# A change to a kernel

A Trainium2 kernel in Tile. Each change is traced through the code before it is run; then its result is given, and at the end why.

## The inputs

From the reference program:

~~~python
D_MODEL = 1024
BATCH = 1
SEQ = 512
DEPTH = 2
GRID_W = 64
CTX_LEN = 256
HEAD_DIM = 64
N_Q_HEADS = 8
N_KV_HEADS = 2
Q_PER_KV = N_Q_HEADS // N_KV_HEADS
ATTN_WIDTH = N_Q_HEADS * HEAD_DIM
KV_WIDTH = N_KV_HEADS * HEAD_DIM
WINDOW = 128
BLOCK = 128
ROPE_BASE = 10000.0
POOL_WINDOWS = (2, 4, 8, 16)
POOL_GROUP = 64
POOL_WIDTH = POOL_GROUP * len(POOL_WINDOWS)
CONV_WIDTH = 256
CONV_K = 31
N_BRANCH = 3
SPLIT_POOL = POOL_WIDTH
SPLIT_Q = SPLIT_POOL + ATTN_WIDTH
SPLIT_K = SPLIT_Q + KV_WIDTH
SPLIT_V = SPLIT_K + KV_WIDTH
SPLIT_CONV = SPLIT_V + 2 * CONV_WIDTH
IN_WIDTH = SPLIT_CONV + N_BRANCH * D_MODEL
D_FF = 4 * D_MODEL
ALPHA = (2 * DEPTH) ** 0.25
BETA = (8 * DEPTH) ** -0.25
LN_EPS = 1e-5
NEG = -1e30
kernel_name = "hybrid_pool_swa_conformer_deepnorm_dit"
_drawn_inputs = setup_inputs
def setup_inputs(seed: int = 0) -> dict:
    key = jax.random.key(seed)
    ks = jax.random.split(key, 32)
    f = jnp.float32
    D = D_MODEL
    def nrm(k, shape, s):
        return jax.random.normal(k, shape, f) * s
    return {
        "x": nrm(ks[0], (BATCH, SEQ, D), 1.0),
        "c": nrm(ks[1], (BATCH, D), 1.0),
        "ctx": nrm(ks[2], (BATCH, CTX_LEN, D), 1.0),
        "c_ctx": nrm(ks[3], (D,), 1.0),
        "w_mod": nrm(ks[4], (DEPTH, D, 6 * D), 0.5 * D ** -0.5),
        "b_mod": nrm(ks[5], (DEPTH, 6 * D), 0.02),
        "w_in": nrm(ks[6], (DEPTH, D, IN_WIDTH), D ** -0.5),
        "b_in": nrm(ks[7], (DEPTH, IN_WIDTH), 0.02),
        "pool_w": nrm(ks[8], (DEPTH, len(POOL_WINDOWS), POOL_GROUP, POOL_GROUP), POOL_GROUP ** -0.5),
        "pool_scale": 1.0 + nrm(ks[9], (DEPTH, POOL_WIDTH), 0.02),
        "w_pool_out": nrm(ks[10], (DEPTH, POOL_WIDTH, D), POOL_WIDTH ** -0.5),
        "attn_sink": nrm(ks[11], (DEPTH, N_Q_HEADS), 0.5),
        "w_attn_out": nrm(ks[12], (DEPTH, ATTN_WIDTH, D), ATTN_WIDTH ** -0.5),
        "conv_w": nrm(ks[13], (DEPTH, CONV_K, CONV_WIDTH), CONV_K ** -0.5),
        "conv_b": nrm(ks[14], (DEPTH, CONV_WIDTH), 0.02),
        "conv_ln_g": 1.0 + nrm(ks[15], (DEPTH, CONV_WIDTH), 0.02),
        "conv_ln_b": nrm(ks[16], (DEPTH, CONV_WIDTH), 0.02),
        "w_conv_out": nrm(ks[17], (DEPTH, CONV_WIDTH, D), CONV_WIDTH ** -0.5),
        "w_out": nrm(ks[18], (DEPTH, D, D), BETA * D ** -0.5),
        "ln1_g": 1.0 + nrm(ks[19], (DEPTH, D), 0.02),
        "ln1_b": nrm(ks[20], (DEPTH, D), 0.02),
        "w_mlp1": nrm(ks[21], (DEPTH, D, D_FF), D ** -0.5),
        "b_mlp1": nrm(ks[22], (DEPTH, D_FF), 0.02),
        "w_mlp2": nrm(ks[23], (DEPTH, D_FF, D), BETA * D_FF ** -0.5),
        "b_mlp2": nrm(ks[24], (DEPTH, D), 0.02),
        "ln2_g": 1.0 + nrm(ks[25], (DEPTH, D), 0.02),
        "ln2_b": nrm(ks[26], (DEPTH, D), 0.02),
    }
def setup_inputs(seed=0):
    import zlib
    import numpy as np
    out = dict(_drawn_inputs(seed))
    spreads = {}
    factors = {'ctx': 8.0,
     'c_ctx': 4.197,
     'b_mod': 3.352,
     'b_in': 8.0,
     'pool_scale': 8.0,
     'attn_sink': 8.0,
     'w_attn_out': 2.76,
     'conv_b': 8.0,
     'conv_ln_g': 8.0,
     'conv_ln_b': 8.0,
     'b_mlp1': 8.0,
     'b_mlp2': 8.0}
    for name, (base, spread) in spreads.items():
        noise = np.random.default_rng([zlib.crc32(name.encode()), seed]).standard_normal(out[name].shape)
        drawn = base * np.exp(spread * noise) if base else spread * noise
        out[name] = __import__('jax').numpy.asarray(drawn.astype(out[name].dtype))
    for name, factor in factors.items():
        out[name] = (out[name] * factor).astype(out[name].dtype)
    return out
~~~

## The kernel

This version passes the check below. Parts that the changes do not touch are left out, as marked.

~~~python
import heapq
from contextlib import ExitStack
import numpy as np
import concourse.bass as bass
import concourse.tile as tile
from concourse import mybir
from concourse._compat import with_exitstack
F32 = mybir.dt.float32
F32R = mybir.dt.float32r
AF = mybir.ActivationFunctionType
ALU = mybir.AluOpType
AX = mybir.AxisListType
PSUM = bass.MemoryType.PSUM
DRAM = bass.MemoryType.DRAM
P = 128
D = 1024
KD = D // P
TL, TC = 512, 256
TA = TL + TC
DEPTH = 2
NH, NKV, HD = 8, 2, 64
SCALE = HD ** -0.5
ALPHA = (2 * DEPTH) ** 0.25
EPS = 1e-5
NEG = -1e30
CK = 31
HALO = CK // 2
PADP = 8
RW = TL + 2 * PADP
RB = 5
NIN = 36
NF = 32
GRP = 4
NGRP = NF // GRP
NRING = 7
W_S = 3500
W_S3 = 12000
W_PT = 5000
W_CN = 10000
W_PV = 1800
NEXTRA = (4, 6)
W_CHAIN = ((51000, 33000, 45000, 45000, 45000, 45000),
           (30000, 42000, 30000, 30000),
           (35000, 35000, 35000, 35000, 80000, 60000))
ON_I0 = "G"
ON_I1 = "GV"
W_MOD = 13000
NST = 3
XTB = 6
WMB = 10
E_A = 100
E_B = 30
W_PP = 2800
W_PC = 0
MODV = (0, 2)
POST = 3
TAIL = 0
TAIL3 = 3
ON_L = "GV"
ON_C = "G"
MODVC = ()
W_VAL = 9000
EV_MOD = 3500
W_CONV0 = 145000
W_CONV1 = 118000
T_POOL, T_Q, T_K, T_V, T_A, T_B, T_G = 0, 2, 6, 7, 8, 10, 12
T_PRE = (T_A, T_B, T_A + 1, T_B + 1, T_POOL)
POOL_W = (2, 4, 8, 16)
SHUF = [(i + 16) % 32 for i in range(32)]
@with_exitstack
def backbone(ctx: ExitStack, tc: tile.TileContext, I: dict, out: bass.AP):
    nc = tc.nc
    V, S, G, T = nc.vector, nc.scalar, nc.gpsimd, nc.tensor
    cst = ctx.enter_context(tc.tile_pool(name="cst", bufs=1))
    ab = ctx.enter_context(tc.tile_pool(name="ab", bufs=1))
    dram = ctx.enter_context(tc.tile_pool(name="dram", bufs=1, space=DRAM))
    psa = ctx.enter_context(tc.tile_pool(name="psa", bufs=2, space=PSUM))
    cnt = {"n": 0}
    def uid(s):
        cnt["n"] += 1
        return f"{s}_{cnt['n']}"
    def bank(pool=None):
        return (pool or psa).tile([P, 512], F32, tag="ps", name=uid("ps"))
    def load(pool, ap, tag, **kw):
        t = pool.tile(list(ap.shape), F32, tag=tag, name=uid(tag), **kw)
        nc.sync.dma_start(out=t, in_=ap)
        return t
    ident = load(cst, I["ident"], "ident")
    idr = cst.tile([P, P], F32R, tag="idr", name="idr")
    V.tensor_copy(idr, ident)
    mhalf = cst.tile([P, 8], F32, tag="mhalf", name="mhalf")
    V.memset(mhalf, -0.5)
    unit = cst.tile([P, 2, 32], F32, tag="unit", name="unit")
# ... lines 94 to 96 left out
    sc = cst.tile([P, KD, 32], F32, tag="sc", name="sc")
    AB = [
        [ab.tile([P, KD, TA], F32R, tag=f"{n}{h}", name=f"act{n}{h}") for h in "hl"]
        for n in "ab"
    ]
    wp = ctx.enter_context(tc.tile_pool(name="wp", bufs=NRING))
    ring = {"n": 0, "lo": 0, "extra": None, "size": NRING, "on": "GGV", "early": 0}
    def raw():
        return wp.tile([P, 512], F32, tag="raw", name=uid("raw"), bufs=5)
    def weight_unit(ap):
        with tc.high_priority(ring["early"]):
            return weight_parts(ap)
    def weight_parts(ap):
        r = raw()
        nc.sync.dma_start(out=r, in_=ap)
        pool = wp if ring["n"] % ring["size"] < NRING else ring["extra"]
        ring["n"] += 1
        wh = pool.tile([P, 512], F32R, tag="wh", name=uid("wh"))
        wl = pool.tile([P, 512], F32R, tag="wl", name=uid("wl"))
        S.copy(wh, r)
        ring["lo"] += 1
        e = V if ring["on"][ring["lo"] % len(ring["on"])] == "V" else G
        e.tensor_tensor(out=wl, in0=r, in1=wh[:].bitcast(F32), op=ALU.subtract)
        return wh, wl
    def weight_a(ap):
        u = [weight_unit(ap[:, c:c + 512]) for c in range(0, ap.shape[1], 512)]
        def at(hl, k):
            return u[k // 4][hl][:, (k % 4) * P:(k % 4 + 1) * P]
        return at
    def mm_a_steps(w, x, ks, outs, w0=0, start=True, stop=True):
        for ps, sl in outs:
            for n, k in enumerate(ks):
                first, last = n == 0, n == len(ks) - 1
                for hl, xi in ((0, 0), (0, 1), (1, 0)):
                    T.matmul(ps, w(hl, w0 + n), x[xi][:, k, sl],
                             start=(start and first and hl == 0 and xi == 0),
                             stop=(stop and last and hl == 1))
                yield 3 * (sl.stop - sl.start)
    def mm_b_steps(ps, x, k0, n, tsl, w, cs=slice(0, 512)):
        for k in range(n):
            wh, wl = w[k][0][:, cs], w[k][1][:, cs]
            T.matmul(ps, x[0][:, k0 + k, tsl], wh, start=(k == 0), stop=False)
            T.matmul(ps, x[0][:, k0 + k, tsl], wl, start=False, stop=False)
            T.matmul(ps, x[1][:, k0 + k, tsl], wh, start=False, stop=(k == n - 1))
            yield 3 * (cs.stop - cs.start)
    modT = {}
    grow = {}
    def mod_steps(i, s, c0, n, chunk, psum=None, ps=None, row=None):
        q = n // 4
        ps = bank(psum) if ps is None else ps
        for k in range(KD):
            for j in range(4):
                if j == 0 or (j * q) % w.shape[-1] == 0:
                    w = chunk()
                    c = c0 + j * q
                    nc.sync.dma_start(out=w, in_=I["wmod"][i, s, k, :, c:c + w.shape[-1]])
                o = (j * q) % w.shape[-1]
                T.matmul(ps[32 * j:32 * j + 32, :q], sc[:, k, :], w[:, o:o + q],
                         start=(k == 0), stop=(k == KD - 1))
                if w.shape[-1] == q and j < 3:
                    yield
            yield
        mod_finish(i, s, c0, n, ps, row)
        yield
    def mod_sums_steps(i, s, chunk, psum):
        rows = 2 if i == 0 or s < 2 else 1
        acc = [chunk() for _ in range(rows)]
        for k in range(KD):
            w = chunk()
            nc.sync.dma_start(out=w, in_=I["wmod"][i, s, k])
            for r in range(rows):
                for h in range(2):
                    o, x = (t[:, h * 512:(h + 1) * 512] for t in (acc[r], w))
                    if k == 0:
                        V.tensor_scalar(out=o, in0=x, scalar1=sc[:, k, r:r + 1], scalar2=None, op0=ALU.mult)
                    else:
                        V.scalar_tensor_tensor(out=o, in0=x, scalar=sc[:, k, r:r + 1], in1=o,
                                               op0=ALU.mult, op1=ALU.add)
            yield
        ps = bank(psum)
        for r in range(rows):
            for j in range(4):
                T.matmul(ps[32 * j:32 * j + 32, :256], unit[:, r, :], acc[r][:, j * 256:(j + 1) * 256],
                         start=(r == 0), stop=(r == rows - 1))
        yield
        mod_finish(i, s, 0, D, ps, None)
        yield
    def mod_finish(i, s, c0, n, ps, row):
        q = n // 4
        if row is None:
            row = cst.tile([P, 256], F32, tag="row", name=uid("row"))
            nc.sync.dma_start(out=row, in_=I["bmod"][i, s])
        V.tensor_add(row, ps[:, :q], row)
        if s in (2, 5):
            V.tensor_scalar(out=row, in0=row, scalar1=(0.5 if s == 2 else 1.0) / ALPHA, scalar2=None,
                            op0=ALU.mult)
            d = dram.tile([2, D], F32, tag=f"g{i}{s}", name=uid("gd"))
            for j in range(4):
                nc.sync.dma_start(out=d[:, j * q:(j + 1) * q], in_=row[32 * j:32 * j + 2, :])
            grow[i, s] = d
        else:
# ... lines 198 to 200 left out
            if (i, s) not in modT:
                modT[i, s] = cst.tile([P, 2, KD], F32, tag=f"mT{i % 2}{s}", name=uid("mT"))
# ... lines 203 to 208 left out
    LS, CS = slice(0, TL), slice(TL, TA)
    def split(hi, lo, src, eh, el):
        if eh is S:
            S.copy(hi, src)
        else:
            eh.tensor_copy(hi, src)
        el.tensor_tensor(out=lo, in0=src, in1=hi.bitcast(F32), op=ALU.subtract)
    def stats(pool, n):
        return pool.tile([P, n, 6], F32, tag=f"st{n}", name=uid("st"), bufs=8 if n < 4 else 1)
    def ln_finish(pool, st, eps=EPS):
        mv = pool.tile([P, 2], F32, tag="mv", name=uid("mv"), bufs=6)
        V.bn_aggr(mv, st)
        rs = pool.tile([P, 3], F32, tag="rs", name=uid("rs"), bufs=6)
        V.tensor_scalar(out=rs[:, 0:1], in0=mv[:, 1:2], scalar1=eps, scalar2=None, op0=ALU.add)
        G.tensor_tensor(out=rs[:, 1:2], in0=rs[:, 0:1], in1=mhalf[:, 0:1], op=ALU.pow)
        V.scalar_tensor_tensor(out=rs[:, 2:3], in0=mv[:, 0:1], scalar=-1.0, in1=rs[:, 1:2],
                               op0=ALU.mult, op1=ALU.mult)
        return mv[:, 0:1], rs[:, 1:2], rs[:, 2:3]
    def ln_stats(pool, xt):
        st = stats(pool, 2)
        for h in range(2):
            V.bn_stats(st[:, h, :], xt[:, h * 512:(h + 1) * 512])
        return ln_finish(pool, st)
    def normalise(h, xt, nt, ln):
        mu, rs, nmr = ln
        if h == 0:
            V.tensor_scalar(out=nt, in0=xt, scalar1=mu, scalar2=rs, op0=ALU.subtract, op1=ALU.mult)
        else:
            S.activation(nt, xt, AF.Identity, bias=nmr, scale=rs)
    def modulate(pool, h, nt, i, s, st, dst, tt, onv):
        sh, scl = modT[i, s][:, st, :], modT[i, s + 1][:, st, :]
        ps = bank()
        for k in range(4):
            T.transpose(ps[:, k * P:(k + 1) * P], nt[:, k * P:(k + 1) * P], ident)
        hf = pool.tile([P, 4, P], F32, tag="hf", name=uid("hf"), bufs=2)
        for k in range(4):
# ... lines 245 to 249 left out
            else:
                S.activation(hf[:, k, :], src, AF.Identity, bias=sh[:, kk:kk + 1],
                             scale=scl[:, kk:kk + 1])
        sl = (slice(None), slice(4 * h, 4 * h + 4), slice(tt * P, (tt + 1) * P))
        split(dst[0][sl], dst[1][sl], hf[:, :, :], S, G)
    def glu(pool, scratch, j, ps_a, ps_b, b_in, st):
        n = TL if st == 0 else TC
        sg = scratch("sgb")
        S.activation(sg[:, :n], ps_b, AF.Sigmoid, bias=b_in[:, T_B + j:T_B + j + 1])
        gl = pool.tile([P, n + 2 * HALO], F32, tag=f"gl{st}", name=uid("gl"), bufs=2)
        G.memset(gl[:, 0:HALO], 0.0)
        G.memset(gl[:, HALO + n:], 0.0)
        mid = gl[:, HALO:HALO + n]
        S.activation(mid, ps_a, AF.Identity, bias=b_in[:, T_A + j:T_A + j + 1])
        G.tensor_tensor(out=mid, in0=mid, in1=sg[:, :n], op=ALU.mult)
        return gl
    def conv(pool, psum, cvec, gls, st):
        n = TL if st == 0 else TC
        ps = psum.tile([P, 1024], F32, tag="S", name=uid("cp"))
        accs = []
        for j in range(2):
            gl, run = gls[j, st], ps[:, j * 512:j * 512 + n]
            acc = pool.tile([P, n], F32, tag=f"ca{st}", name=uid("ca"), bufs=2)
            V.tensor_scalar(out=run, in0=gl[:, 0:n], scalar1=cvec[:, j, 0:1], scalar2=cvec[:, j, 31:32],
                            op0=ALU.mult, op1=ALU.add)
            for k in range(1, CK):
                V.scalar_tensor_tensor(out=run if k < CK - 1 else acc, in0=gl[:, k:k + n],
                                       scalar=cvec[:, j, k:k + 1], in1=run, op0=ALU.mult, op1=ALU.add)
            accs.append(acc)
        return accs
    def conv_norm(pool, scratch, cvec, accs, st, dst):
        n = TL if st == 0 else TC
        base = 0 if st == 0 else TL
        for b0 in range(0, n, 256):
            pt, pb = bank(), bank()
            for q in range(2):
                for j in range(2):
# ... lines 287 to 289 left out
            for q in range(2):
                x = pt[:, q * 256:(q + 1) * 256]
                sb = stats(pool, 1)
                V.bn_stats(sb[:, 0, :], x)
                mu, rs, _ = ln_finish(pool, sb)
                V.tensor_scalar(out=nt[:, q * 256:(q + 1) * 256], in0=x, scalar1=mu, scalar2=rs,
                                op0=ALU.subtract, op1=ALU.mult)
# ... lines 297 to 301 left out
            for j in range(2):
                g, b = cvec[:, j, 32:33], cvec[:, j, 33:34]
                y = scratch("cy")[:, :256]
                V.tensor_scalar(out=y, in0=pb[:, j * 256:(j + 1) * 256], scalar1=g, scalar2=b,
                                op0=ALU.mult, op1=ALU.add)
                sg = scratch("cs")[:, :256]
                S.activation(sg, y, AF.Sigmoid)
                V.tensor_mul(y, y, sg)
                sl = (slice(None), 2 + j, slice(base + b0, base + b0 + 256))
                split(dst[0][sl], dst[1][sl], y[:, :], V, G)
            yield 2000
    def pool_branch(scratch, j, ps, b_in, inv, st, dst):
# ... lines 314 to 339 left out
        for h in range(2):
            lvl = 2 * j + 1 + h
            r = slice(64 * h, 64 * h + 64)
            t = s[lvl]
            V.scalar_tensor_tensor(out=d[r, :], in0=t[r, PADP:PADP + n], scalar=1.0 / (1 << lvl),
# ... lines 345 to 348 left out
        sl = (slice(None), 4 + j, slice(base, base + n))
        split(dst[0][sl], dst[1][sl], d[:, :], V, G)
    def rope(sh, qf, cs):
        V.stream_shuffle(out=sh, in_=qf[:, LS], mask=SHUF)
        G.tensor_tensor(out=sh, in0=sh, in1=cs[:, 1, :], op=ALU.mult)
        V.tensor_mul(qf[:, LS], qf[:, LS], cs[:, 0, :])
        V.tensor_add(qf[:, LS], qf[:, LS], sh)
    def softmax_pv(pp, pss, g, Pt, vtiles, negm, sums, V_, sink, dst, qsl):
        es = pp.tile([P, 4], F32, tag="es", name=uid("es"), bufs=2)
# ... lines 358 to 368 left out
        def transposes(ns):
            big = pss.tile([P, 1024], F32, tag="S", name=uid("pt"))
            for n in ns:
                pt = big[:, (n % 2) * 512:(n % 2 + 1) * 512]
                for a in range(4):
                    T.transpose(pt[:, a * P:(a + 1) * P], Pt[a][:, n * P:(n + 1) * P], ident)
                pts.append(pt)
# ... lines 376 to 378 left out
        for n0 in range(0, nt, 2):
# ... lines 380 to 382 left out
            for n in ns:
                ph = pp.tile([P, 512], F32R, tag="pth", name=uid("pth"), bufs=2)
                pl = pp.tile([P, 512], F32R, tag="ptl", name=uid("ptl"), bufs=2)
# ... lines 386 to 394 left out
        t1 = pp.tile([P, 512], F32R, tag="pth", name=uid("pth"), bufs=2)[0:64, :].bitcast(F32)
        t1 = t1.rearrange("p (a q) -> p a q", a=4)
        S.copy(t1, po[64:128, :].rearrange("p (a q) -> p a q", a=4))
        ot = pp.tile([P, 2, P], F32, tag="ot", name=uid("ot"), bufs=1)
# ... lines 399 to 401 left out
        sl = (slice(None), slice(4 + 2 * g, 6 + 2 * g), qsl)
        split(dst[0][sl], dst[1][sl], ot[:, :, :], V, G)
    def attn_ctx(pp, pss, g, nb, Q, KH, KL, V_, nsink, sink, dst):
        qsl = slice(TL + nb * P, TL + (nb + 1) * P)
        s = pss.tile([P, 1024], F32, tag="S", name=uid("S"))
# ... lines 407 to 410 left out
        negm = pp.tile([P, 4], F32, tag="ngm", name=uid("ngm"), bufs=3)
        mx = pp.tile([P, 4], F32, tag="mx", name=uid("mx"), bufs=3)
        V.tensor_reduce(out=mx, in_=s.rearrange("p (a k) -> p a k", a=4), axis=AX.X, op=ALU.max)
        V.scalar_tensor_tensor(out=negm, in0=mx, scalar=-SCALE, in1=nsink[:, 4 * g:4 * g + 4],
                               op0=ALU.mult, op1=ALU.min)
        sums = pp.tile([P, 4], F32, tag="sums", name=uid("sums"), bufs=3)
        Pt = []
        for a in range(4):
            p = pp.tile([P, 640], F32, tag="P", name=uid("P"), bufs=8)
# ... lines 420 to 424 left out
    def attn_lat(pp, pss, g, n, Q, KH, KL, V_, nsink, sink, dst, masks):
# ... lines 426 to 430 left out
        negm = pp.tile([P, 4], F32, tag="ngm", name=uid("ngm"), bufs=3)
        mx = pp.tile([P, 4], F32, tag="mx", name=uid("mx"), bufs=3)
        sums = pp.tile([P, 4], F32, tag="sums", name=uid("sums"), bufs=3)
        Pt = []
        for a in range(4):
            s = pss.tile([P, 1024], F32, tag="S", name=uid("S"))
# ... lines 437 to 451 left out
            p = pp.tile([P, 640], F32, tag="P", name=uid("P"), bufs=8)
# ... lines 453 to 460 left out
    def tick(cols):
        pe["t"] += cols
        while pe["due"] and pe["due"][0][0] <= pe["t"]:
            drain(heapq.heappop(pe["due"])[2])
        if pe["pace"] is not None and pe["t"] >= pe["next"]:
            pe["next"] = pe["t"] + pe["every"]
            next(pe["pace"], None)
    def drain(steps):
        for cols in steps:
            tick(cols)
    def later(cols, steps):
        pe["n"] += 1
        heapq.heappush(pe["due"], (pe["t"] + cols, pe["n"], steps))
    def flush():
        while pe["due"]:
            drain(heapq.heappop(pe["due"])[2])
    def ready(left):
        while len(pe["due"]) > left:
            drain(heapq.heappop(pe["due"])[2])
    def pace(steps, every, start=0):
        pe["pace"], pe["every"], pe["next"] = steps, every, pe["t"] + start
    consts = {}
    def fetch(i):
        consts[i] = [load(cst, I[n] if n == "inv" else I[n][i], n)
                     for n in ("b_in", "cvec", "inv", "psc", "sink")]
    def w_phase(i, A, B, has_ctx, pre, todo):
        outs_all = [(0, LS), (1, CS)] if has_ctx else [(0, LS)]
        LC = [sl for _, sl in outs_all]
        W = TA if has_ctx else TL
        with ExitStack() as ph:
            sm = ph.enter_context(tc.tile_pool(name=f"smW{i}", bufs=1, reuse_waits="tile"))
# ... lines 492 to 494 left out
            nsink = sm.tile([P, NH], F32, tag="nsink", name=uid("nsink"))
            V.tensor_scalar(out=nsink, in0=sink, scalar1=-1.0, scalar2=None, op0=ALU.mult)
            bg = sm.tile([P, 3 * KD], F32, tag="bg", name=uid("bg"))
            V.tensor_scalar(out=bg, in0=b_in[:, T_G:], scalar1=0.5, scalar2=None, op0=ALU.mult)
            mg = ph.enter_context(tc.tile_pool(name=f"mg{i}", bufs=4 if todo else 6, reuse_waits="tile"))
            sgd = [dram.tile([P, W], F32, tag=f"sg{i}{m}", name=uid("sgd")) for m in range(KD)]
            mfd = [dram.tile([P, W], F32, tag=f"mf{i}{m}", name=uid("mfd")) for m in range(KD)]
            mix = ph.enter_context(ExitStack())
            kv = mix.enter_context(tc.tile_pool(name=f"kv{i}", bufs=1, reuse_waits="tile"))
            t12 = mix.enter_context(ExitStack())
            cp = t12.enter_context(tc.tile_pool(name=f"cp{i}", bufs=1, side="right", reuse_waits="tile"))
            def scratch(name):
                return cp.tile([P, RW], F32, tag="t", name=uid(name), bufs=RB)
# ... lines 508 to 512 left out
            psg = ph.enter_context(tc.tile_pool(name=f"psg{i}", bufs=2, space=PSUM, reuse_waits="tile"))
            pss = mix.enter_context(tc.tile_pool(name=f"pss{i}", bufs=2, space=PSUM, reuse_waits="tile"))
            if todo:
                pace((x for s in todo[:1] for x in mod_steps(i, s, 0, D, lambda: mg.tile(
                    [P, W], F32, tag="sg", name=uid("wm"))[:, :512])), 10000, 20000)
            def proj(t, sls):
                w = weight_a(I["win"][i, t])
                o = [(bank(psg)[:, :sl.stop - sl.start], sl) for sl in sls]
                drain(mm_a_steps(w, A, range(KD), o))
                return [x[0] for x in o]
            pend = []
            def gate_steps(m, b, w2=None, ks=(), done=None):
                t = KD * b + m
                w = weight_a(I["win"][i, T_G + t])
                g = mg.tile([P, W], F32, tag="sg", name=uid("sg"))
# ... lines 528 to 536 left out
                return g
            def piece(w, ks, w0, g, o, done):
                while ks[0] not in mixed:
                    yield None
                yield from branch_steps(w, ks, w0, g, [o], psg)
                if done:
                    done(g)
            def branch_steps(w, ks, w0, g, outs, pool):
                for _, sl in outs:
                    ps = bank(pool)[:, :sl.stop - sl.start]
                    yield from mm_a_steps(w, B, ks, [(ps, sl)], w0)
                    V.scalar_tensor_tensor(out=g[:, sl], in0=g[:, sl], scalar=1.0, in1=ps,
                                           op0=ALU.add, op1=ALU.mult)
# ... lines 550 to 554 left out
                def merge(m, e):
                    G.tensor_tensor(out=d[m], in0=d[m], in1=e, op=ALU.add)
                    nc.sync.dma_start(out=mfd[m], in_=d.pop(m))
# ... lines 558 to 565 left out
            def weight_half(m):
                w = weight_unit(I["wbr"][i, m][:, 0:4 * P])
                return lambda hl, k: w[hl][:, k * P:(k + 1) * P]
            mixed = set()
            other = gated_steps()
            def cover(cols):
                while cols > 0:
                    c = next(other, None)
                    if c is None:
                        return
                    tick(c)
                    cols -= c
            cs = load(kv, I["cs"], "cs")
            masks = kv.tile([P, 2, P], F32R, tag="masks", name=uid("masks"))
            KH = [kv.tile([P, TA], F32R, tag=f"kh{g}", name=uid("kh")) for g in range(NKV)]
            KL = [kv.tile([P, TA], F32R, tag=f"kl{g}", name=uid("kl")) for g in range(NKV)]
            V_ = kv.tile([P, 6, NKV, P], F32R, tag="V", name=uid("V"))
            def evac(ps, t):
                qf = kv.tile([P, TA], F32, tag="qf", name=uid("qf"))
                for st, p_ in enumerate(ps):
                    sl = (LS, CS)[st]
                    S.activation(qf[:, sl], p_, AF.Identity, bias=b_in[:, t:t + 1])
                return qf
            def query(Q, g, jj, temp):
                t = T_Q + 2 * g + jj
                qf = evac(proj(t, LC), t)
                rope(temp, qf, cs)
                for par in range(2):
                    r = slice(64 * par, 64 * par + 64)
                    ro = slice(64 - 64 * par, 128 - 64 * par)
                    q = Q[2 * jj + par]
                    S.copy(q[r, :W], qf[r, :W])
                    V.tensor_tensor(out=q[ro, :W], in0=qf[r, :W], in1=q[r, :W].bitcast(F32),
                                    op=ALU.subtract)
# ... lines 600 to 610 left out
            def values():
                pt = pss.tile([P, 1024], F32, tag="S", name=uid("vt"))
                for t in range(6):
                    T.transpose(pt[:, t * P:(t + 1) * P], vf[:, t * P:(t + 1) * P], ident)
                src = pt[:, :6 * P].rearrange("p (t g d) -> p t g d", t=6, g=NKV)
                for g in range(NKV):
                    for t in (slice(0, 4), slice(4, 6)):
                        vh, vl = (V_[:, t, g, c:c + 64] for c in (0, 64))
                        S.copy(vh, src[:, t, g, :])
                        V.tensor_tensor(out=vl, in0=src[:, t, g, :], in1=vh.bitcast(F32), op=ALU.subtract)
                yield 0
# ... lines 622 to 631 left out
            Q = [kv.tile([P, W], F32R, tag=f"q{a}", name=uid("q")) for a in range(4)]
# ... lines 633 to 637 left out
            def pool_products():
                for j in range(2):
                    pw = scratch("pw")[:, :P]
                    nc.sync.dma_start(out=pw, in_=I["poolw"][i, j])
                    pwh = cp.tile([P, P], F32R, tag="pwh", name=uid("pwh"))
                    pwl = cp.tile([P, P], F32R, tag="pwl", name=uid("pwl"))
# ... lines 644 to 668 left out
            pp = mix.enter_context(tc.tile_pool(name=f"pp{i}", bufs=1, side="right", reuse_waits="tile"))
            if todo:
                for _ in pe["pace"]:
                    pass
                pace((x for s in todo[1:] for x in mod_steps(i, s, 0, D, lambda: pp.tile(
                    [P, 256], F32, tag="wm", name=uid("wm"), bufs=3))), EV_MOD)
            def items():
                for g in range(NKV):
                    if g:
                        Q[:] = [kv.tile([P, W], F32R, tag=f"q{a}", name=uid("q")) for a in range(4)]
                        for jj in range(2):
                            query(Q, g, jj, pp.tile([P, TL], F32, tag="rt", name=uid("rt"), bufs=1))
                    for n in range(4):
                        yield attn_lat(pp, pss, g, n, Q, KH, KL, V_, nsink, sink, B, masks)
                        if has_ctx and n % 2:
                            yield attn_ctx(pp, pss, g, n // 2, Q, KH, KL, V_, nsink, sink, B)
            queue, flight = items(), {"n": 0, "scores": False, "busy": False, "products": None, "held": []}
            def launch():
                while flight["n"] < 2 and not flight["scores"] and not flight["busy"]:
                    flight["busy"] = True
                    x = next(queue, None)
                    flight["busy"] = False
                    if x is None:
                        return
                    flight["n"] += 1
                    flight["scores"] = True
                    later(0, block_steps(x))
            def block_steps(x):
                r = next(x, 0)
                if r is None:
                    flight["scores"] = False
                    later(0, block_steps(x))
                    launch()
# ... lines 702 to 707 left out
                elif r[0] == "products":
                    if flight["products"]:
                        flight["held"].append(resume(x))
                    else:
                        yield from resume(x)
# ... lines 713 to 715 left out
            def resume(x):
                flight["products"] = x
                yield from block_steps(x)
            launch()
            while pe["due"]:
                c = next(other, None)
                if c is None:
                    drain(heapq.heappop(pe["due"])[2])
                else:
                    tick(c)
# ... lines 726 to 730 left out
            pace(None, 0)
            ring["on"] = "GV"
            fin = ph.enter_context(tc.tile_pool(name=f"fin{i}", bufs=3, reuse_waits="tile"))
            drain(other)
            for m in range(KD):
                w = weight_a(I["wbr"][i, m][:, 4 * P:8 * P])
                g = fin.tile([P, W], F32, tag="g", name=uid("fg"))
                nc.sync.dma_start(out=g, in_=sgd[m])
                d = fin.tile([P, W], F32, tag="d", name=uid("fd"))
                nc.sync.dma_start(out=d, in_=mfd[m])
                drain(branch_steps(w, (4, 5, 6, 7), 0, g, outs_all, psg))
                V.tensor_add(d, d, g)
                split(A[0][:, m, :W], A[1][:, m, :W], d[:, :], S, G)
# ... lines 744 to 746 left out
            pace(None, 0)
    xres = {}
    def m_phase(i, A, B, has_ctx, last, todo):
        NT = 6 if has_ctx else 4
        ph = ExitStack()
        psp = ExitStack()
        wx = ph.enter_context(tc.tile_pool(name=f"wx{i}", bufs=NEXTRA[not has_ctx], reuse_waits="tile"))
        sm = ph.enter_context(tc.tile_pool(name=f"smM{i}", bufs=1, reuse_waits="tile"))
        bcp = ph.enter_context(tc.tile_pool(name=f"bc{i}", bufs=4, side="right", reuse_waits="tile"))
        psb = psp.enter_context(tc.tile_pool(name=f"psbM{i}", bufs=5, space=PSUM, reuse_waits="tile"))
        psm = psp.enter_context(tc.tile_pool(name=f"psmM{i}", bufs=1, space=PSUM, reuse_waits="tile"))
        ring.update(extra=wx, size=NRING + NEXTRA[not has_ctx], n=0)
        ws = [weight_unit(I["wout"][i, 0, k]) for k in range(KD)]
        b1 = load(sm, I["b1"][i], "b1")
        def bcast(ap, name):
            t = bcp.tile([P, D], F32, tag="bc", name=uid(name))
            nc.sync.dma_start(out=t, in_=ap.partition_broadcast(P))
            return t
        def rows(tag):
            return [sm.tile([P, D], F32, tag="R", name=uid(tag), bufs=NT) for _ in range(NT)]
        def temp(name):
            return sm.tile([P, 512], F32, tag="t5", name=uid(name), bufs=4)
        def half(src, h):
            t = temp("xh")
            nc.sync.dma_start(out=t, in_=src[:, h * 512:(h + 1) * 512])
            return t
        def post(y, st, lng, lnb, mode=POST):
            mu, rs, nmr = ln_finish(sm, st, EPS / ALPHA ** 2)
            for h in range(2):
                yh, hs = y[:, h * 512:h * 512 + 512], slice(h * 512, h * 512 + 512)
                if (mode >> h) & 1:
                    V.scalar_tensor_tensor(out=yh, in0=yh, scalar=mu, in1=lng[:, hs],
                                           op0=ALU.subtract, op1=ALU.mult)
                    V.scalar_tensor_tensor(out=yh, in0=yh, scalar=rs, in1=lnb[:, hs],
                                           op0=ALU.mult, op1=ALU.add)
                else:
                    S.activation(yh, yh, AF.Identity, bias=nmr, scale=rs)
                    V.tensor_mul(yh, yh, lng[:, hs])
                    G.tensor_tensor(out=yh, in0=yh, in1=lnb[:, hs], op=ALU.add)
        def norm_mod(y, li, s, tt, wait):
            ln = ln_stats(sm, y)
            for h in range(2):
                yh = y[:, h * 512:(h + 1) * 512]
                normalise(1, yh, yh, ln)
            p0 = tc.cur_priority
            def transposes():
                for h in range(2):
                    with tc.high_priority(tc.cur_priority - p0):
                        modulate(sm, h, y[:, h * 512:(h + 1) * 512], li, s, tt // 4, B, tt,
                                 MODVC if s == 0 else MODV)
                    yield 1024
            later(wait, transposes())
        gb = [bcast(grow[i, 2][st], "g1") for st in range(2 if has_ctx else 1)]
        lng, lnb = bcast(I["ln1_g"][i], "lng"), bcast(I["ln1_b"][i], "lnb")
        R = rows("R")
        sts = [stats(sm, 2) for _ in range(NT)]
        x1d = [dram.tile([P, D], F32, tag=f"x1_{i}_{tt}", name=uid("x1d")) for tt in range(NT)]
        passes = [(0, range(2)), (1, range(4)), (0, range(2, 4))]
        if has_ctx:
            passes = [(0, range(2)), (1, range(4)), (0, range(2, NT)), (1, range(4, NT))]
        seen = set()
        for h, tts in passes:
            if seen:
                ring["early"] = E_A
                ws = [weight_unit(I["wout"][i, h, k]) for k in range(KD)]
                ring["early"] = 0
            hs = slice(h * 512, (h + 1) * 512)
            for tt in tts:
                xh = half(xres[tt], h)
                ps = bank(psb)
                drain(mm_b_steps(ps, A, 0, KD, slice(tt * P, (tt + 1) * P), ws))
                V.tensor_mul(ps, ps, gb[tt // 4][:, hs])
                V.tensor_add(R[tt][:, hs], ps, xh)
                V.bn_stats(sts[tt][:, h, :], R[tt][:, hs])
                if tt in seen:
                    post(R[tt], sts[tt], lng, lnb)
                    nc.sync.dma_start(out=x1d[tt], in_=R[tt])
                    norm_mod(R[tt], i, 3, tt, W_CHAIN[0 if has_ctx else 1][tt])
                seen.add(tt)
        acc = None
        streams = [LS] + ([CS] if has_ctx else [])
        def hidden(ps, sl, ft, k):
            n = sl.stop - sl.start
            r = temp("hr")[:, :n]
            S.activation(r, ps, AF.Relu, bias=b1[:, ft:ft + 1])
            S.activation(r, r, AF.Square)
            split(A[0][:, k, sl], A[1][:, k, sl], r, V, V)
        def mlp1(ft, sls, w=None):
            w = w or weight_a(I["w1"][i, ft])
            for sl in sls:
                ps = bank(psb)[:, :sl.stop - sl.start]
                drain(mm_a_steps(w, B, range(KD), [(ps, sl)]))
                hidden(ps, sl, ft, ft % (2 * GRP))
        def mlp2(g, ws, tts, hs=(0, 1), outer=False):
            order = [(h, tt) for tt in tts for h in hs] if outer else [(h, tt) for h in hs for tt in tts]
            for h, tt in order:
                if (g, h) not in ws:
                    ws[g, h] = [weight_unit(I["w2"][i, g, h, k]) for k in range(GRP)]
                parts = [slice(0, 512)]
                if last and done.get((tt, h)) == NGRP - 1 and tt == NT - 1:
                    parts = [slice(0, 256), slice(256, 512)]
                pss = []
                for cs in parts:
                    pss.append(bank(psb)[:, cs])
                    drain(mm_b_steps(pss[-1], A, (g * GRP) % (2 * GRP), GRP, slice(tt * P, (tt + 1) * P),
                                     ws[g, h], cs))
                ps = pss[0]
                hs_ = slice(h * 512, (h + 1) * 512)
                a = acc[tt][:, hs_]
                done[tt, h] = done.get((tt, h), 0) + 1
                if done[tt, h] < NGRP:
                    V.tensor_add(a, ps, a)
                    if done[tt, h] == NGRP - 1:
                        V.tensor_mul(a, a, gb[tt // 4][:, hs_])
                        G.tensor_tensor(out=a, in0=a, in1=half(x1d[tt], h), op=ALU.add)
                    continue
                for cs, ps in zip(parts, pss):
                    V.tensor_mul(ps, ps, gb[tt // 4][:, hs_][:, cs])
                    V.tensor_add(a[:, cs], ps, a[:, cs])
                st = sts[tt]
                m = st.shape[1] // 2
                for n in range(m):
                    V.bn_stats(st[:, h * m + n, :], a[:, n * 512 // m:(n + 1) * 512 // m])
                if done[tt, 1 - h] < NGRP:
                    continue
                post(acc[tt], sts[tt], lng, lnb, POST if not last else TAIL3 if tt == NT - 1 else TAIL)
                if last:
                    for q in range(2):
                        qs = slice(q * 512, q * 512 + 512)
                        nc.sync.dma_start(out=out[tt * P:(tt + 1) * P, qs], in_=acc[tt][:, qs])
                    continue
                if tt < 4:
                    xres[tt] = dram.tile([P, D], F32, tag=f"x2_{i}_{tt}", name=uid("x2d"))
                    nc.sync.dma_start(out=xres[tt], in_=acc[tt])
                norm_mod(acc[tt], i + 1, 0, tt, W_CHAIN[2][tt])
        done = {}
        w = [weight_a(I["w1"][i, f]) for f in range(GRP)]
        acc = rows("acc")
        for t in acc:
            nc.sync.dma_start(out=t, in_=I["b2"][i].partition_broadcast(P))
        w2s = {}
        for n, sl in enumerate([slice(0, 256), slice(256, 512)] + ([CS] if has_ctx else [])):
            ready(2 if n == 0 or (n == 1 and has_ctx) else 0)
            for f in range(len(w)):
                mlp1(f, [sl], w[f])
            if n == 0 and not has_ctx:
                mlp2(0, w2s, range(2), (0,))
            if n == 1 and has_ctx:
                w.append(weight_a(I["w1"][i, GRP]))
                mlp1(GRP, [LS], w[GRP])
        ring["on"] = "GGV"
        if todo:
            pace((x for a in todo for x in mod_sums_steps(*a, lambda: bcp.tile(
                [P, D], F32, tag="bc", name=uid("wm")), psm)), W_MOD)
        for g in range(NGRP):
            if len(w) <= (g + 1) * GRP < NF:
                mlp1((g + 1) * GRP, streams)
            if g == NGRP - 2:
                if todo:
                    for _ in pe["pace"]:
                        pass
                pace(None, 0)
                gb = [bcast(grow[i, 5][st], "g2") for st in range(2 if has_ctx else 1)]
                lng, lnb = bcast(I["ln2_g"][i], "lng"), bcast(I["ln2_b"][i], "lnb")
                sts = [stats(sm, 4 if last and tt == NT - 1 else 2) for tt in range(NT)]
            if g == 0 and not has_ctx:
                mlp2(g, w2s, range(2, 4), (0,))
                mlp2(g, w2s, range(4), (1,))
            elif g < NGRP - 2 or (g == NGRP - 2 and not has_ctx):
                mlp2(g, w2s, range(NT))
            elif g == NGRP - 2:
                mlp2(g, w2s, range(4))
            else:
                ring["on"] = ON_L
                mlp2(g, w2s, range(4), outer=True)
                if has_ctx:
                    ring["on"] = ON_C
                    mlp2(g, w2s, range(4, NT))
                    w2s = {}
                    ring["early"] = E_B
                    mlp2(g - 1, w2s, range(4, NT))
                    ring["early"] = 0
            w2s = {k: v for k, v in w2s.items() if k[0] >= g}
            for f in range(1, GRP):
                if g + 1 < NGRP:
                    mlp1((g + 1) * GRP + f, streams)
        pre = None
        if not last:
            ws = [weight_a(I["win"][i + 1, t]) for t in T_PRE]
            pss = [bank(psb) for _ in T_PRE]
            for c in (0, 256):
                ready(2 if c else 4)
                for w, ps in zip(ws, pss):
                    drain(mm_a_steps(w, B, range(KD), [(ps[:, c:c + 256], slice(c, c + 256))]))
            flush()
            fetch(i + 1)
            pre = {"ps": pss, "close": psp.close}
        ring.update(extra=None, size=NRING, n=0)
        ph.close()
        if last:
            psp.close()
        return pre
    A, B = AB
    for tt in range(6):
        xres[tt] = I["x"][tt * P:(tt + 1) * P, :] if tt < 4 else I["ctx"][(tt - 4) * P:(tt - 3) * P, :]
    ring["on"] = "V"
    with tc.manual_schedule(engines={mybir.EngineType.PE}):
        psp = ExitStack()
        psb = psp.enter_context(tc.tile_pool(name="psb", bufs=5, space=PSUM, reuse_waits="tile"))
        with tc.tile_pool(name="init", bufs=1, reuse_waits="tile") as ip, \
                tc.tile_pool(name="psi", bufs=1, space=PSUM, reuse_waits="tile") as psi:
# ... lines 958 to 960 left out
            nT = ip.tile([P, KD, TA], F32, tag="nT", name="nT")
            xts = []
            for tt in range(6):
                xts.append(ip.tile([P, D], F32, tag="xt", name=uid("xt"), bufs=6))
                nc.sync.dma_start(out=xts[tt], in_=xres[tt])
            brow = load(ip, I["bmod0"], "brow")
            def mods(c):
                pm = bank(psi)
                for n, s in enumerate((1, 0)):
                    yield from mod_steps(0, s, c * 512, 512, lambda: ip.tile(
                        [P, 512], F32, tag="wm", name=uid("wm"), bufs=WMB), ps=pm[:, n * 256:n * 256 + 256],
                        row=brow[:, 2 * s + c, :])
            def scale_shift(ks, st, sl, e):
                for k in ks:
                    sh, scl = modT[0, 0][:, st, k:k + 1], modT[0, 1][:, st, k:k + 1]
                    S.activation(A[0][:, k, sl], nT[:, k, sl], AF.Identity, bias=sh, scale=scl)
                    V.tensor_scalar(out=nT[:, k, sl], in0=nT[:, k, sl], scalar1=scl, scalar2=sh,
                                    op0=ALU.mult, op1=ALU.add)
                    e.tensor_tensor(out=A[1][:, k, sl], in0=nT[:, k, sl], in1=A[0][:, k, sl].bitcast(F32),
                                    op=ALU.subtract)
            steps = mods(0)
            for tt in range(6):
                ln = ln_stats(ip, xts[tt])
                for h in range(2):
                    hs = xts[tt][:, h * 512:(h + 1) * 512]
                    normalise(h, hs, hs, ln)
                    ps = bank()
                    for k in range(4):
                        T.transpose(ps[:, k * P:(k + 1) * P], hs[:, k * P:(k + 1) * P], ident)
# ... lines 990 to 997 left out
            for _ in steps:
                pass
            pres = [bank(psb) for _ in T_PRE]
            for c in range(2):
                ring["on"] = (ON_I0, ON_I1)[c]
                ws = [weight_a(I["win"][0, t][:, c * 512:c * 512 + 512]) for t in T_PRE]
                scale_shift(range(4 * c, 4 * c + 4), 0, LS, V)
                steps = mods(1) if c == 0 else iter(())
                parts = [mm_a_steps(w, A, range(4 * c, 4 * c + 4), [(ps, LS)], start=not c, stop=c > 0)
                         for w, ps in zip(ws, pres)]
                for _ in range(4):
                    for p in parts:
# ... lines 1010 to 1018 left out
        for i in range(DEPTH):
            last = i == DEPTH - 1
            w_phase(i, A, B, not last, pre, () if i else (2, 3, 4))
            todo = [] if last else [(i, 5)] + [(i + 1, s) for s in range(6)]
            pre = m_phase(i, A, B, not last, last, todo)
            A, B = B, A
def _pack(inp):
    f = np.float32
    a = {k: np.asarray(v) for k, v in inp.items()}
    o = {"x": a["x"][0], "ctx": a["ctx"][0]}
    cT = np.zeros((P, KD, 32), f)
# ... lines 1030 to 1039 left out
    def cols(w, n):
        return w.reshape(DEPTH, KD, P, n, P).transpose(0, 3, 2, 1, 4).reshape(DEPTH, n, P, KD * P)
    o["win"] = cols(a["w_in"], NIN)
    o["b_in"] = a["b_in"].reshape(DEPTH, NIN, P).transpose(0, 2, 1)
# ... lines 1044 to 1057 left out
    o["wout"] = a["w_out"].reshape(DEPTH, KD, P, 2, 512).transpose(0, 3, 1, 2, 4)
    o["w1"] = cols(a["w_mlp1"], NF)
    o["b1"] = a["b_mlp1"].reshape(DEPTH, NF, P).transpose(0, 2, 1)
    o["w2"] = a["w_mlp2"].reshape(DEPTH, NGRP, GRP, P, 2, 512).transpose(0, 1, 4, 2, 3, 5)
    o["b2"] = a["b_mlp2"]
    for k in ("ln1_g", "ln1_b", "ln2_g", "ln2_b"):
# ... lines 1064 to 1071 left out
    sign = np.where(e < 16, f(-1), f(1))[:, None]
    o["cs"] = np.stack([np.cos(ang), np.sin(ang) * sign], axis=1).astype(f)
    q, k = np.arange(P)[:, None], np.arange(P)[None]
    o["masks"] = np.concatenate([np.where(k >= q, 0, NEG), np.where(k <= q, 0, NEG)], axis=1).astype(f)
    iv = np.zeros((P, 2, 16), f)
    for g, w in enumerate(POOL_W):
        tt = np.arange(8)
# ... lines 1079 to 1083 left out
    o["inv"] = iv
    return {k: np.ascontiguousarray(v, dtype=v.dtype) for k, v in o.items()}
def kernel(**inputs):
    import concourse.bacc as bacc
    from concourse.bass_utils import run_bass_kernel_spmd
    arrays = {f"in_{k}": v for k, v in _pack(inputs).items()}
    nc = bacc.Bacc("TRN2", target_bir_lowering=False, num_devices=1, dynamic_dma_scratch_size=512)
    I = {
        k[3:]: nc.dram_tensor(k, v.shape, mybir.dt.from_np(v.dtype), kind="ExternalInput").ap()
        for k, v in arrays.items()
    }
    out = nc.dram_tensor("out_0", (TL, D), F32, kind="ExternalOutput").ap()
    with tile.TileContext(nc) as tc:
        backbone(tc, I, out)
    r = run_bass_kernel_spmd(nc, [arrays], core_ids=[0])
    return np.asarray(r.results[0]["out_0"]).reshape(1, TL, D)
~~~

## The check

Each version is built for the chip and then run in the instruction-level simulator with its race detector on. The run must end, and the outputs must be finite and agree with the reference within bounds. A version can fail by a data race, a semaphore race, a deadlock, NaN or inf, wrong values, a read of memory that it has not written, or a refusal by the build. The simulator fills memory that was never written with NaN and refuses most reads of bytes that still belong to an earlier tile. Tile gives a tile its slot at its first write; tiles of one tag take their slots in the order in which the code first writes them, while other ready work may be reordered; a deadlock over slots is found when the kernel is built.

## Change 1, to the kernel above

~~~diff
--- before.py
+++ after.py
@@ -111,7 +111,7 @@
         nc.sync.dma_start(out=r, in_=ap)
         pool = wp if ring["n"] % ring["size"] < NRING else ring["extra"]
         ring["n"] += 1
-        wh = pool.tile([P, 512], F32R, tag="wh", name=uid("wh"))
+        wh = pool.tile([P, 512], F32R, tag="wh", name=uid("wh")); import traceback; print("UNIT", cnt["n"], ring["n"], [f.lineno for f in traceback.extract_stack()[-6:-1]])
         wl = pool.tile([P, 512], F32R, tag="wl", name=uid("wl"))
         S.copy(wh, r)
         ring["lo"] += 1
@@ -132,12 +132,12 @@
                              start=(start and first and hl == 0 and xi == 0),
                              stop=(stop and last and hl == 1))
                 yield 3 * (sl.stop - sl.start)
-    def mm_b_steps(ps, x, k0, n, tsl, w, cs=slice(0, 512)):
+    def mm_b_steps(ps, x, k0, n, tsl, w, cs=slice(0, 512), start=True, stop=True):
         for k in range(n):
             wh, wl = w[k][0][:, cs], w[k][1][:, cs]
-            T.matmul(ps, x[0][:, k0 + k, tsl], wh, start=(k == 0), stop=False)
+            T.matmul(ps, x[0][:, k0 + k, tsl], wh, start=(start and k == 0), stop=False)
             T.matmul(ps, x[0][:, k0 + k, tsl], wl, start=False, stop=False)
-            T.matmul(ps, x[1][:, k0 + k, tsl], wh, start=False, stop=(k == n - 1))
+            T.matmul(ps, x[1][:, k0 + k, tsl], wh, start=False, stop=(stop and k == n - 1))
             yield 3 * (cs.stop - cs.start)
     modT = {}
     grow = {}
@@ -863,22 +863,46 @@
                 for cs, ps in zip(parts, pss):
                     V.tensor_mul(ps, ps, gb[tt // 4][:, hs_][:, cs])
                     V.tensor_add(a[:, cs], ps, a[:, cs])
-                st = sts[tt]
-                m = st.shape[1] // 2
-                for n in range(m):
-                    V.bn_stats(st[:, h * m + n, :], a[:, n * 512 // m:(n + 1) * 512 // m])
-                if done[tt, 1 - h] < NGRP:
-                    continue
-                post(acc[tt], sts[tt], lng, lnb, POST if not last else TAIL3 if tt == NT - 1 else TAIL)
-                if last:
-                    for q in range(2):
-                        qs = slice(q * 512, q * 512 + 512)
-                        nc.sync.dma_start(out=out[tt * P:(tt + 1) * P, qs], in_=acc[tt][:, qs])
-                    continue
-                if tt < 4:
-                    xres[tt] = dram.tile([P, D], F32, tag=f"x2_{i}_{tt}", name=uid("x2d"))
-                    nc.sync.dma_start(out=xres[tt], in_=acc[tt])
-                norm_mod(acc[tt], i + 1, 0, tt, W_CHAIN[2][tt])
+                finish(tt, h)
+        def finish(tt, h):
+            hs_ = slice(h * 512, (h + 1) * 512)
+            a, st = acc[tt][:, hs_], sts[tt]
+            m = st.shape[1] // 2
+            for n in range(m):
+                V.bn_stats(st[:, h * m + n, :], a[:, n * 512 // m:(n + 1) * 512 // m])
+            if done[tt, 1 - h] < NGRP:
+                return
+            post(acc[tt], sts[tt], lng, lnb, POST if not last else TAIL3 if tt == NT - 1 else TAIL)
+            if last:
+                for q in range(2):
+                    qs = slice(q * 512, q * 512 + 512)
+                    nc.sync.dma_start(out=out[tt * P:(tt + 1) * P, qs], in_=acc[tt][:, qs])
+                return
+            if tt < 4:
+                xres[tt] = dram.tile([P, D], F32, tag=f"x2_{i}_{tt}", name=uid("x2d"))
+                nc.sync.dma_start(out=xres[tt], in_=acc[tt])
+            norm_mod(acc[tt], i + 1, 0, tt, W_CHAIN[2][tt])
+        def context_end(g, ws):
+            tts = range(4, NT)
+            pss = {(tt, h): bank(psb) for tt in tts for h in range(2)}
+            for gg, first in ((g, True), (g - 1, False)):
+                for h in range(2):
+                    if (gg, h) not in ws:
+                        ring["early"] = E_B
+                        ws[gg, h] = [weight_unit(I["w2"][i, gg, h, k]) for k in range(GRP)]
+                        ring["early"] = 0
+                    for tt in tts:
+                        ps, hs_ = pss[tt, h], slice(h * 512, (h + 1) * 512)
+                        drain(mm_b_steps(ps, A, (gg * GRP) % (2 * GRP), GRP, slice(tt * P, (tt + 1) * P),
+                                         ws[gg, h], start=first, stop=not first))
+                        done[tt, h] += 1
+                        if not first:
+                            x1 = half(x1d[tt], h)
+                            V.tensor_add(ps, ps, acc[tt][:, hs_])
+                            V.tensor_mul(ps, ps, gb[1][:, hs_])
+                            V.tensor_add(acc[tt][:, hs_], ps, x1)
+                            finish(tt, h)
+                    del ws[gg, h]
         done = {}
         w = [weight_a(I["w1"][i, f]) for f in range(GRP)]
         acc = rows("acc")
@@ -921,11 +945,7 @@
                 mlp2(g, w2s, range(4), outer=True)
                 if has_ctx:
                     ring["on"] = ON_C
-                    mlp2(g, w2s, range(4, NT))
-                    w2s = {}
-                    ring["early"] = E_B
-                    mlp2(g - 1, w2s, range(4, NT))
-                    ring["early"] = 0
+                    context_end(g, w2s)
             w2s = {k: v for k, v in w2s.items() if k[0] >= g}
             for f in range(1, GRP):
                 if g + 1 < NGRP:
~~~

### Trace

1. The hunks, in order.
 - `weight_parts`: a `print` with a traceback is added after the `wh` tile() call. It touches no buffer.
 - `mm_b_steps`: new `start=True, stop=True` arguments gate the accumulate flags of the PSUM bank `ps`.
 - `mlp2`: the tail becomes `finish(tt, h)`, covering `sts`, `acc`, `out`, `xres` and `norm_mod`.
 - `context_end(g, ws)`: new. It touches four `psb` banks (tag "ps"), the `wh`/`wl` tags of `wp`/`wx` through `ws`, `done`, `acc`, `x1d`, and `gb[1]`.
 - Group loop: the two `mlp2(..., range(4, NT))` calls, `w2s = {}` and the two `ring["early"]` lines give way to `context_end(g, w2s)`.

2. The print. It reads `cnt["n"]`, defined at the top of `backbone`, and `ring["n"]`, already raised by one. The `import traceback` sits inside the function, so the name is bound. No instruction is emitted. Closed.

3. `mm_b_steps`. With the defaults, `start and k == 0` equals the old `k == 0`, and `stop` likewise, so old callers are unchanged. In `context_end` the first pass (`gg = 7`) has start=True, stop=False. The second (`gg = 6`) has start=False, stop=True. The Trainium skill's PSUM page says that a matmul without the first flag adds where the written bit is set. The first pass wrote all 512 columns on all 128 partitions of that bank, so the second adds. Each (tt, h) has a bank of its own, so no other group's start clears it. Closed.

4. PSUM count. `psb` has bufs=5, `psa` 2 and `psm` 1, which makes eight banks. `context_end` takes four of the five. First writes go (4,0), (5,0), (4,1), (5,1), while the dict creates them as (4,0), (4,1), (5,0), (5,1). Slots go by first write, all four tiles have one shape, and each is held through its own name. Earlier `psb` tiles end with `mlp2(g, w2s, range(4), outer=True)`, whose readers do not depend on `context_end`. `modulate` uses `bank()`, which is `psa`. Closed.

5. `finish` and counts. `NT = 6`, so `tts` is 4 and 5. Groups 0 to 5 ran `mlp2(g, w2s, range(NT))`, so `done[4, h]` is 6 on entry, below `NGRP - 1`, and `acc` holds the plain sum with bias. The passes raise `done` to 7 and then 8. In the second pass, (4,0) finds `done[4,1]` = 7, so `finish` returns after its statistics; (4,1) finds `done[4,0]` = 8 and goes on to `post`. The arithmetic (ps + acc)·gate + x1 matches the former add, gate, add. `V.tensor_add(ps, ps, acc...)` has one PSUM input and a 4-byte output, so it is legal. `gb[1]` exists because `has_ctx` gives two entries. Hidden slices: group 7 uses (28 % 8) = 4, group 6 uses 0, and both still sit in A because no `mlp1` runs after block 31. Closed.

6. The weights. Which units does `ws[6, h]` name in the second pass? The test is `if (gg, h) not in ws:`. Before the change `w2s = {}` ran ahead of the group-6 products and forced a reload. Now the dict passed in is `w2s` itself.
 - At g = 6: `mlp2(g, w2s, range(4))` stores `ws[6,0]` and `ws[6,1]`, four units each.
 - The end of that trip runs `w2s = {k: v for k, v in w2s.items() if k[0] >= g}` with g = 6, so the keys (6,0) and (6,1) stay.
 - At g = 7: `mlp2(g, w2s, range(4), outer=True)` adds (7,0) and (7,1).
 - `context_end` handles `gg = 7` (both present, then deleted). For `gg = 6` both keys are present too, so nothing is loaded, and the matmuls read the units loaded during trip 6.

 The suspicion stays open: do those units remain in their slots that long?

7. Slot count. In this phase `has_ctx` is true, so `NEXTRA[not has_ctx]` is `NEXTRA[0]` = 4, and `ring["size"]` is 7 + 4 = 11. That is seven `wh` slots in `wp` and four in `wx`, with the same for `wl`. Units in code order from trip 6's `ws[6,0]` on:
 - `ws[6,0]` and `ws[6,1]`: 8 units, now with a last read inside `context_end`.
 - `mlp1(29)`, `mlp1(30)`, `mlp1(31)`: 2 units each, 6 in all.
 - `ws[7,0]` and `ws[7,1]`: 8 units, last read in `context_end`'s first pass.

 A tile's slot is released only after all of its accessors. Eight units of group 6 leave 11 − 8 = 3 slots over both pools. The eight units of group 7 are also all held until the first pass of `context_end`, since ctx tiles read both halves there. That asks for 8 + 8 = 16 units at once against 11, however they divide between `wp` and `wx`.

8. Can an order of execution escape this? The group-6 read in `context_end` comes after the group-7 read: both accumulate into the same bank `pss[tt, h]`, `start=first` sits on group 7, and the PE stream is under `tc.manual_schedule(engines={mybir.EngineType.PE})`, so code order is kept. The cycle follows. `S.copy(wh, r)` for some unit of groups 29 to 31 or 7 needs a slot held by a group-6 unit. That slot frees only after the `gg = 6` matmul of `context_end`. That matmul stands behind the matmuls of blocks 29 to 31 and of group 7, which need the waiting unit. `ring["early"]` is not even raised, since the load branch is never taken, and priority would not create a slot anyway.

9. Could this instead read another tile's bytes? That would need the slot to be handed on while a traced reader remains. Release waits on every accessor, so the later unit waits instead. Reuse without a wait would contradict that rule, so the stale-read outcome is not the one that follows.

10. Remaining places. `del ws[gg, h]` removes Python keys only; the tiles' recorded readers stay. The filter after `context_end` then sees an empty dict. With `i = 1`, `has_ctx` is false and `context_end` never runs; its `mlp2` path through `finish` is as before, and `finish` is defined before its first call. `half(x1d[tt], h)` uses "t5" with 4 slots, each consumed by the next vector add. These close.

11. Weighing. Accumulation, banks, counts and values hold. The one fault is the dropped `w2s = {}`: the retained (6, h) keys stretch eight weight units across the loading of fourteen others in an 11-slot ring. It is certain on every schedule and arises over slots while the kernel is built. The forecast is a deadlock reported by the build.

Verdict before the run: it deadlocks (chance of passing: 3 in 100).

### Result

The version deadlocked.

~~~text
DeadlockException: Deadlock detected!
Tile wh_1912_10638 (needed by I-10640, InstTensorCopy from kernel.py::116) is waiting for a slot of tag 'wh' of pool 'wx0' (bufs=4); all of that tag's slots are held by wh_1855_10308, wh_1858_10314, wh_1861_10320, wh_1872_10398.
Tile raw_1940_10760 (needed by I-10761, InstDMACopy from kernel.py::111) is waiting for a slot of tag 'raw' of pool 'wp' (bufs=5); all of that tag's slots are held by raw_1911_10636, raw_1914_10642, raw_1921_10708, raw_1924_10714, raw_1937_10754.
Tile wh_1938_10756 (needed by I-10758, InstTensorCopy from kernel.py::116) is waiting for a slot of tag 'wh' of pool 'wp' (bufs=7); all of that tag's slots are held by wh_1852_10302, wh_1875_10404, wh_1878_10410, wh_1881_10416, wh_1928_10722, wh_1931_10728, wh_1935_10750.
If the tiles on a line above must be live at the same time, raise bufs= for their tag or give some of them another tag.
  line 1116, in kernel: with tile.TileContext(nc) as tc:
~~~

## Trying a fix

Steps 6 to 8 found it: wh_1912, the first unit of block 31, waits in wx0 behind group-6 units wh_1855 to wh_1872; wh_1852 and wh_1875 to wh_1881 hold four wp slots. The (6, h) keys must go before `context_end`, restoring the reload.

~~~diff
--- before.py
+++ after.py
@@ -946,4 +946,5 @@
                 if has_ctx:
                     ring["on"] = ON_C
+                    w2s = {k: v for k, v in w2s.items() if k[0] >= g}
                     context_end(g, w2s)
             w2s = {k: v for k, v in w2s.items() if k[0] >= g}
~~~

At g = 7 only the (7, h) keys enter `context_end`, so the group-6 pass loads eight fresh units. Each reuses a slot whose last reader stands earlier in the PE order, eleven units back, and trip 6's units end with their row-tile 3 products. The remaining risk is the four banks held across both passes while five serve `psb`; nothing else takes a `psb` bank there, and `modulate` uses `psa`. A second fault looks unlikely. Chance of passing: 90 in 100.

The patched version passed the check.

The run confirms that the build now orders and that the outputs agree with the reference, though not on a chip. The patch cures the fault: the load branch of `context_end` is taken for group 6. It gives up the reuse of eight units, not the joint accumulation. "The (6, h) keys must go" is too strong: by the same rule, loading group 6 in `context_end` whether or not its keys are there would also spare the old units that reader, though this was not run. No hunk was run alone.

## Why change 1 failed

A slot is released only after its tile's last reader, and a Python key that survives lets later code add a reader. The rule comes from Tile's releases, which depend on all accessors. Before the change `w2s = {}` protected these lines: the old group-6 units had their last read in `mlp2(g, w2s, range(4))`, and the context rows loaded fresh ones.

On a chip. The build stops while the instructions are being ordered, so no program exists and nothing reaches a chip.

The trace in hindsight. Steps 6 to 8 decided it: the surviving keys, 16 units against 11 slots, and the PE order.

Step 7's "leave 11 − 8 = 3 slots over both pools" recounts correctly. The message places all three in `wp` and none in `wx0`, so block 31, not group 7, has the first unit that never gets a slot. In step 8, "groups 29 to 31" should read blocks 29 to 31; there are only eight groups.

Step 10 is false in "each consumed by the next vector add". After `x1 = half(x1d[tt], h)`, the next add is `V.tensor_add(ps, ps, acc[tt][:, hs_])`. `x1` is read by `V.tensor_add(acc[tt][:, hs_], ps, x1)`, two instructions later. The slip does not matter to the slots.

The deadlock bears out step 9: the later unit waits. It did not test steps 3 to 5; the patched version's pass agrees with them, without testing any of them alone.

To carry over. When code that dropped cached tiles is changed, list which of them survive to a later read. In each pool, take the slots that they hold until that read from `bufs`; the rest must hold the tiles that have to be live together before it.
